# A change to a kernel

A Trainium2 kernel in Tile for eight cores. Each change is traced through the code before it is run; then its result is given, and at the end why.

## The inputs

From the reference program:

~~~python
D_MODEL = 1024
BATCH = 1
SEQ = 2048
DEPTH = 2
N_A = DEPTH // 2
N_B = DEPTH - N_A
RET_HEADS = 4
RET_QK_DIM = D_MODEL // RET_HEADS
RET_V_DIM = 2 * RET_QK_DIM
RET_V_TOTAL = RET_HEADS * RET_V_DIM
RET_CHUNK = 128
A_IN_WIDTH = 2 * D_MODEL + 2 * RET_V_TOTAL
SWA_HEAD_DIM = 64
SWA_Q_HEADS = D_MODEL // SWA_HEAD_DIM
SWA_KV_HEADS = SWA_Q_HEADS // 8
SWA_GROUP = SWA_Q_HEADS // SWA_KV_HEADS
SWA_Q_WIDTH = SWA_Q_HEADS * SWA_HEAD_DIM
KV_WIDTH = SWA_KV_HEADS * SWA_HEAD_DIM
WINDOW = 128
BLOCK = 128
REL_BUCKETS = 32
REL_MAX_DIST = 128
EPS = 1e-6
kernel_name = "yoco_retention_swa_sink_hybrid"
_drawn_inputs = setup_float32
def setup_float32(seed: int = 0) -> dict:
    key = jax.random.key(0)
    ks = jax.random.split(key, 13)
    def nrm(k, shape, scale):
        return jax.random.normal(k, shape, jnp.float32) * scale
    return {
        "x": nrm(ks[0], (BATCH, SEQ, D_MODEL), 1.0),
        "a_norm_g": 1.0 + nrm(ks[1], (N_A, D_MODEL), 0.02),
        "a_w_in": nrm(ks[2], (N_A, D_MODEL, A_IN_WIDTH), D_MODEL ** -0.5),
        "a_w_out": nrm(ks[3], (N_A, RET_V_TOTAL, D_MODEL), RET_V_TOTAL ** -0.5),
        "kv_norm_g": 1.0 + nrm(ks[4], (D_MODEL,), 0.02),
        "w_kv": nrm(ks[5], (D_MODEL, 2 * KV_WIDTH), D_MODEL ** -0.5),
        "k_norm_g": 1.0 + nrm(ks[6], (SWA_HEAD_DIM,), 0.02),
        "rel_bias": nrm(ks[7], (REL_BUCKETS, SWA_Q_HEADS), 0.5),
        "b_norm_g": 1.0 + nrm(ks[8], (N_B, D_MODEL), 0.02),
        "b_w_in": nrm(ks[9], (N_B, D_MODEL, 2 * SWA_Q_WIDTH), D_MODEL ** -0.5),
        "b_q_norm_g": 1.0 + nrm(ks[10], (N_B, SWA_HEAD_DIM), 0.02),
        "b_sinks": nrm(ks[11], (N_B, SWA_Q_HEADS), 1.0),
        "b_w_out": nrm(ks[12], (N_B, SWA_Q_WIDTH, D_MODEL), SWA_Q_WIDTH ** -0.5),
    }
def setup_float32(seed=0):
    import zlib
    import numpy as np
    out = dict(_drawn_inputs(seed))
    spreads = {}
    factors = {'kv_norm_g': 8.0, 'k_norm_g': 8.0, 'b_norm_g': 8.0, 'b_q_norm_g': 8.0, 'b_sinks': 56.228}
    for name, (base, spread) in spreads.items():
        noise = np.random.default_rng([zlib.crc32(name.encode()), seed]).standard_normal(out[name].shape)
        drawn = base * np.exp(spread * noise) if base else spread * noise
        out[name] = __import__('jax').numpy.asarray(drawn.astype(out[name].dtype))
    for name, factor in factors.items():
        out[name] = (out[name] * factor).astype(out[name].dtype)
    return out
def setup_inputs():
    return {k: jnp.asarray(v).astype(jnp.bfloat16) for k, v in setup_float32(0).items()}
~~~

## The kernel

This version passes the check below. Parts that the changes do not touch are left out, as marked.

~~~python
import math
import ml_dtypes
import numpy as np
import concourse.bass as bass
import concourse.tile as tile
from concourse import mybir
from concourse.masks import make_identity
from concourse.libnrt import CoreAddress, get_dma_mask_from_physical, logical_to_physical_core_id
from concourse.kernels.custom_comms.mesh import (
    tile_mesh_allgather_device,
)
BF = mybir.dt.bfloat16
F16 = mybir.dt.float16
F32 = mybir.dt.float32
ALU = mybir.AluOpType
AF = mybir.ActivationFunctionType
AX = mybir.AxisListType
GROUP = [list(range(8))]
# ... lines 19 to 24 stand in the diff
    angle = (1.0 / (np.float32(10000.0) ** np.linspace(0.0, 1.0, 128, dtype=np.float32))).astype(np.float32)
    pos = np.arange(2048, dtype=np.float32)[:, None]
    ang = (pos * angle).astype(np.float32).astype(np.float64)
    cs = np.stack([np.cos(ang), np.sin(ang)], 0)
    cs = cs.reshape(2, 8, 256, 128).transpose(1, 3, 0, 2)
    lg = np.log(1.0 - 2.0 ** (-5.0 - np.arange(4)))
    i = np.arange(256)
    qd = np.exp((i[None, :] + 1 - 128) * lg[:, None])
    ck = cs.astype(np.float16)
    cq = (cs[:, :, None] * qd[None, None, :, None, :]).astype(np.float16)
    pc = np.zeros((8, 128, NPC), np.float32)
    j = np.arange(128)
    for jt in range(2):
        for h in range(4):
            pc[:, :, jt * 4 + h] = np.exp((127 - (j + jt * 128)) * lg[h]) / 16.0
            pc[:, :, 8 + jt * 4 + h] = np.exp((255 - (j + jt * 128)) * lg[h])
    for c in range(8):
        pc[c, :, 16] = np.exp(256 * lg[c // 2])
    pc[0, :, 17] = BIG
    pc[:, 1:, 18] = 1.0
    sscale = [float(np.exp(128 * lg[h]) / 16.0) for h in range(4)]
    tri = (j[:, None] <= i[None, :]).astype(np.float16)
    m = np.arange(384)
    dist = 255 - m
    valid = (dist >= 0) & (dist < 128) & (m < 383)
    d = np.clip(dist, 0, 127)
    df = np.maximum(d, 1).astype(np.float32)
    large = 16 + (np.log(df / np.float32(16)) / np.float32(math.log(8.0)) * np.float32(16)).astype(np.int32)
    bucket = np.where(d < 16, d, np.minimum(large, 31))
    oh = np.zeros((33, 384), np.float32)
    for mm in range(384):
        if valid[mm]:
            oh[bucket[mm], mm] = -1.0
        else:
            oh[32, mm] = 1.0
    return ck, cq, pc, tri, oh.astype(ml_dtypes.bfloat16), sscale
def kernel(tc, ins, outs):
    nc = tc.nc
    x_d = ins["x"][0]
    win_d = ins["a_w_in"][0]
    wout_d = ins["a_w_out"][0]
    wkv_d = ins["w_kv"]
    wb_d = ins["b_w_in"][0]
    wbo_d = ins["b_w_out"][0]
    out_d = outs[0][0]
    ck_np, cq_np, pc_np, tri_np, oh_np, sscale = make_tables()
    ck_c = nc.inline_tensor(ck_np, name="ck_tab")
    cq_c = nc.inline_tensor(cq_np, name="cq_tab")
    pc_c = nc.inline_tensor(pc_np, name="pc_tab")
    tri_c = nc.inline_tensor(tri_np, name="tri_tab")
    oh_c = nc.inline_tensor(oh_np, name="oh_tab")
    flip_c = nc.inline_tensor(np.ascontiguousarray(np.eye(128, dtype=np.float16)[::-1]), name="flip_tab")
    with (
        tc.sbuf_pool(name="c1", bufs=1) as cp,
        tc.sbuf_pool(name="wts", bufs=1) as wp,
        tc.sbuf_pool(name="wk", bufs=1) as sp,
        tc.psum_pool(name="ps", bufs=1) as pp,
        tc.tile_pool(name="dr", bufs=1, space=bass.MemoryType.DRAM) as dp,
    ):
        def mm_ps(shape=(128, 512), dt=F32):
# ... lines 85 to 92 stand in the diff
        for rt in range(2):
            t = cp.tile([128, 1024], BF, name=f"xr{rt}")
            nc.sync.dma_start(out=t[:], in_=x_d[rt * 128:(rt + 1) * 128, :])
            xr.append(t)
        ga = cp.tile([128, 8], BF, name="ga")
        gkv = cp.tile([128, 8], BF, name="gkv")
        gb = cp.tile([128, 8], BF, name="gb")
        ident = cp.tile([128, 128], F16, name="ident")
        with nc.allow_non_contiguous_dma("small vectors"):
            nc.scalar.dma_start(out=ga[:], in_=ins["a_norm_g"][0].rearrange("(k p) -> p k", p=128))
        identb = cp.tile([128, 128], BF, name="identb")
        make_identity(nc, identb[:])
        nc.vector.tensor_copy(ident[:], identb[:])
        wk = []
        for kt in range(8):
            t = wp.tile([128, 1024], BF, name=f"wk{kt}", tag="k2", bufs=11)
            nc.sync.dma_start(out=t[:], in_=win_d[kt * 128:(kt + 1) * 128, 1024:2048])
            wk.append(t)
        def hold(load, after):
            if after is not None:
                tc.add_manual_dep(load.ins, after.ins.name,
                                  mybir.DependencyInfo(mybir.DependencyClass.Sync, mybir.DependencyReason.DATA),
                                  reason="the exchange takes the DMA queues first")
        def wcols(src, lo, after=None):
            t = wtile("w")
            hold(nc.sync.dma_start(out=t[:], in_=src[:, lo:lo + 512].rearrange("(k p) f -> p k f", p=128)), after)
            return t
        def wrows(src, g, after=None):
            t = wtile("w")
            hold(nc.sync.dma_start(out=t[:].rearrange("p a b -> p (a b)").rearrange("p (k f) -> p k f", k=4),
                                   in_=src[g * 512:(g + 1) * 512, :].rearrange("(k p) f -> p k f", p=128)), after)
            return t
        def alltoall(out, in_):
            with tc.collective(replica_groups=GROUP, shared_outs=[out[:]], sems=1) as cc:
                inc = cc.remote_dma_broadcast_einops(out[:], in_[:], remote_sem=cc.sems[0],
                                                     rearrange="R P S F -> S P R F")
                cc.wait_inc(cc.sems[0], inc, acquire=[out[:]])
            return cc.last_trigger
        pid = nc.sync.partition_id()
        ck = cp.tile([128, 2, 256], F16, name="ck")
        nc.sync.dma_start(out=ck[:], in_=ck_c[bass.ds(pid, 1)].rearrange("o p a b -> (o p) a b"))
        pc = cp.tile([128, NPC], F32, name="pc")
        nc.sync.dma_start(out=pc[:], in_=pc_c[bass.ds(pid, 1)].rearrange("o p a -> (o p) a"))
        wv = [wcols(win_d, 2048 + h * 512) for h in range(2)]
        tri = cp.tile([128, 256], F16, name="tri")
        nc.sync.dma_start(out=tri[:], in_=tri_c[:, :])
        relb = cp.tile([33, 16], BF, name="relb")
        nc.vector.memset(relb[:], BIG)
        nc.sync.dma_start(out=relb[0:32, :], in_=ins["rel_bias"][:, :])
        oh = cp.tile([33, 384], BF, name="oh")
        nc.sync.dma_start(out=oh[:], in_=oh_c[:, :])
        wv += [wcols(win_d, 2048 + h * 512) for h in range(2, 4)]
        with nc.allow_non_contiguous_dma("small vectors"):
            nc.sync.dma_start(out=gkv[:], in_=ins["kv_norm_g"][:].rearrange("(k p) -> p k", p=128))
            nc.sync.dma_start(out=gb[:], in_=ins["b_norm_g"][0].rearrange("(k p) -> p k", p=128))
            gq = cp.tile([128, 1], BF, name="gq")
            gk = cp.tile([128, 1], BF, name="gk")
            for hf in range(2):
                nc.sync.dma_start(out=gq[hf * 64:(hf + 1) * 64, :], in_=ins["b_q_norm_g"][0].unsqueeze(1))
                nc.sync.dma_start(out=gk[hf * 64:(hf + 1) * 64, :], in_=ins["k_norm_g"][:].unsqueeze(1))
            snk = cp.tile([128, 16], BF, name="snk")
            nc.sync.dma_start(out=snk[:], in_=ins["b_sinks"][:, :].to_broadcast([128, 16]))
        flip = cp.tile([128, 128], F16, name="flip")
        nc.sync.dma_start(out=flip[:], in_=flip_c[:, :])
        wkv = cp.tile([128, 8, 256], BF, name="wkv")
        nc.sync.dma_start(out=wkv[:], in_=wkv_d.rearrange("(k p) f -> p k f", p=128))
        cq = wp.tile([128, 4, 2, 256], F16, name="cq", tag="f4", bufs=8)
        nc.sync.dma_start(out=cq[:], in_=cq_c[bass.ds(pid, 1)].rearrange("o p h a b -> (o p) h a b"))
        gtb = cp.tile([16, 384], BF, name="gtb")
        gdr = dp.tile([16, 384], BF, name="gdr")
        nb = cp.tile([128, 16, 3, 128], BF, name="nb")
# ... lines 164 to 166 left out
        half = cp.tile([128, 16], F32, name="half")
        nc.gpsimd.memset(half[:], -0.5)
        wz = sp.tile([128, 512], BF, name="sqo", bufs=2)
        nc.vector.memset(wz[:], 0.0)
        wps = mm_ps()
        for k in range(5):
            nc.tensor.matmul(wps[:], wz[:, 0:128], wz[:], start=k == 0, stop=k == 4)
        def rstd_of(ss, n, name, eps=EPS):
            w = ss.shape[1]
            r = sp.tile([128, w], F32, name=name + "r", bufs=4)
            e = sp.tile([128, w], F32, name=name + "e", bufs=4)
            nc.gpsimd.tensor_scalar(e[:], ss[:], 1.0 / n, eps, op0=ALU.mult, op1=ALU.add)
            nc.gpsimd.tensor_tensor(r[:], e[:], half[:, 0:w], op=ALU.pow)
            return r
        def rope(ps, cst, dst):
            pr = sp.tile([128, 2, 256], F16, name="pr", tag="k1", bufs=6)
            nc.scalar.copy(pr[:], ps[:].rearrange("p (a b) -> p a b", a=2))
            t1 = sp.tile([128, 2, 256], F16, name="t1", tag="k1", bufs=6)
            t2 = sp.tile([128, 2, 256], F16, name="t2", tag="k1", bufs=6)
            nc.vector.tensor_tensor(t1[:], pr[:], cst[:, 0:1, :].to_broadcast([128, 2, 256]), op=ALU.mult)
            nc.vector.tensor_tensor(t2[:], pr[:], cst[:, 1:2, :].to_broadcast([128, 2, 256]), op=ALU.mult)
            nc.vector.tensor_tensor(dst[:, 0, :], t1[:, 0, :], t2[:, 1, :], op=ALU.subtract)
            nc.vector.tensor_tensor(dst[:, 1, :], t1[:, 1, :], t2[:, 0, :], op=ALU.add)
        with tc.manual_schedule(engines={mybir.EngineType.PE, mybir.EngineType.DVE}):
            gaf = wp.tile([128, 8, 128], F16, name="gaf", tag="k2", bufs=11)
            nc.vector.tensor_copy(gaf[:], ga[:].unsqueeze(2).to_broadcast([128, 8, 128]))
            xT = wp.tile([128, 8, 256], F16, name="xT", tag="f4", bufs=8)
            for rt in range(2):
                tp = tp_ps(dt=BF)
                for kt in range(8):
                    nc.tensor.transpose(tp[:, kt * 128:(kt + 1) * 128], xr[rt][:, kt * 128:(kt + 1) * 128], identb[:])
                for hf in range(2):
                    nc.vector.tensor_tensor(
                        xT[:, hf * 4:hf * 4 + 4, rt * 128:(rt + 1) * 128],
                        tp[:, hf * 512:(hf + 1) * 512].rearrange("p (k c) -> p k c", k=4),
                        gaf[:, hf * 4:hf * 4 + 4, :], op=ALU.mult)
            rx = []
            epsx = []
            kps = [mm_ps() for _ in range(4)]
            for kt in range(8):
                for h in range(4):
                    wv2 = wk[kt][:, h * 256:(h + 1) * 256].rearrange("p (f two) -> p two f", two=2)
                    for e in range(2):
                        nc.tensor.matmul(kps[h][:, e * 256:(e + 1) * 256], wv2[:, e, :], xT[:, kt, :],
                                         start=(kt == 0 and e == 0), stop=(kt == 7 and e == 1))
            kT = []
            for h in range(4):
                t = cp.tile([128, 2, 256], F16, name=f"kT{h}")
                rope(kps[h], ck[:], t)
                kT.append(t)
            pcs = cp.tile([128, 16], F32, name="pcs")
            pcv = pc[:, 0:16].rearrange("p (a b h) -> p b a h", a=2, b=2)
            psv = pcs[:].rearrange("p (a b h) -> p b a h", a=2, b=2)
            for rt in range(2):
                sq = wp.tile([128, 1024], BF, name="sqs", tag="k2", bufs=11)
                ss = sp.tile([128, 1], F32, name="ss", bufs=4)
                nc.scalar.activation(sq[:], xr[rt][:], AF.Square, accum_out=ss[:])
                ex = cp.tile([128, 1], F32, name=f"ex{rt}")
                nc.gpsimd.tensor_scalar(ex[:], ss[:], 1.0 / 1024.0, EPS, op0=ALU.mult, op1=ALU.add)
                r = cp.tile([128, 1], F32, name=f"rx{rt}")
                nc.gpsimd.tensor_tensor(r[:], ex[:], half[:, 0:1], op=ALU.pow)
                ep = cp.tile([128, 1], F32, name=f"epsx{rt}")
                nc.gpsimd.tensor_scalar(ep[:], ex[:], EPS, None, op0=ALU.mult)
                r2 = cp.tile([128, 1], F32, name=f"r2{rt}")
                nc.vector.reciprocal(r2[:], ex[:])
                nc.vector.tensor_scalar(psv[:, rt], pcv[:, rt], r2[:, 0:1], None, op0=ALU.mult)
# ... lines 233 to 235 left out
        gkvf = cp.tile([128, 8], F32, name="gkvf")
        nc.gpsimd.tensor_copy(gkvf[:], gkv[:])
        for kt in range(8):
            nc.gpsimd.tensor_scalar(wkvs[:, kt, :], wkv[:, kt, :], gkvf[:, kt:kt + 1], None, op0=ALU.mult)
        gbf = cp.tile([128, 8, 128], F16, name="gbf")
        nc.gpsimd.tensor_copy(gbf[:], gb[:].unsqueeze(2).to_broadcast([128, 8, 128]))
        gqf = cp.tile([128, 1], F32, name="gqf")
        nc.gpsimd.tensor_scalar(gqf[:], gq[:], -0.125, None, op0=ALU.mult)
        gkf = cp.tile([128, 1], F32, name="gkf")
        nc.gpsimd.tensor_copy(gkf[:], gk[:])
        vt = [wp.tile([128, 4, 512], F16, name=f"v{rt}", tag="f4", bufs=8) for rt in range(2)]
        krow = [wp.tile([128, 4, 256], F16, name=f"krow{rt}", tag="k2", bufs=11) for rt in range(2)]
        def v_head(h):
            for rt in range(2):
                ps = mm_ps()
                for kt in range(8):
                    nc.tensor.matmul(ps[:], xT[:, kt, rt * 128:(rt + 1) * 128], wv[h][:, kt, :],
                                     start=kt == 0, stop=kt == 7)
                nc.scalar.copy(vt[rt][:, h, :], ps[:])
        st = sp.tile([128, 8, 512], F16, name="S", tag="st", bufs=3)
        def k_rows(h):
            tp = tp_ps((128, 2, 2, 128))
            for rt in range(2):
                for e in range(2):
                    nc.tensor.transpose(tp[:, rt, e, :], kT[h][:, e, rt * 128:(rt + 1) * 128], ident[:])
            for rt in range(2):
                nc.vector.tensor_scalar(krow[rt][:, h, :], tp[:, rt].rearrange("p a b -> p (a b)"),
                                        pcs[:, 8 + rt * 4 + h:9 + rt * 4 + h], None, op0=ALU.mult)
        def s_head(h):
            for e in range(2):
                ps = mm_ps()
# ... lines 267 to 271 left out
        with tc.manual_schedule(engines={mybir.EngineType.PE}):
# ... lines 273 to 290 left out
            rcv = sp.tile([128, 8, 512], F16, name="R", tag="st", bufs=3)
# ... lines 292 to 295 left out
            for h in range(4):
                ps = mm_ps()
                w = wq[h // 2]
                for e in range(2):
                    for kt in range(8):
                        wv2 = w[:, kt, (h % 2) * 256:(h % 2 + 1) * 256].rearrange("p (f two) -> p two f", two=2)
                        nc.tensor.matmul(ps[:, e * 256:(e + 1) * 256], wv2[:, e, :], xT[:, kt, :],
                                         start=(kt == 0 and e == 0), stop=(kt == 7 and e == 1))
                t = cp.tile([128, 2, 256], F16, name=f"qT{h}")
                rope(ps, cq[:, h], t)
                qT.append(t)
            pre = sp.tile([128, 8, 512], F16, name="PRE", tag="st", bufs=3)
            nc.gpsimd.memset(pre[:, 0, :], 0.0)
            nc.vector.tensor_copy(pre[:, 1, :], rcv[:, 0, :])
            for c in range(1, 7):
                scan = nc.vector.scalar_tensor_tensor(pre[:, c + 1, :], pre[:, c, :], pc[:, 16:17], rcv[:, c, :],
                                               op0=ALU.mult, op1=ALU.add)
            sin = sp.tile([128, 8, 512], F16, name="SIN", tag="st", bufs=3)
            alltoall(sin, pre)
        def scores(h):
            ps = mm_ps()
# ... lines 317 to 320 left out
            t = cp.tile([128, 384], F16, name=f"sT{h}")
            nc.vector.scalar_tensor_tensor(t[:, 0:256], ps[:, 0:256], pcs[:, h:h + 1], tri[:], op0=ALU.mult, op1=ALU.mult)
            nc.vector.scalar_tensor_tensor(t[:, 256:384], ps[:, 256:384], pcs[:, 4 + h:5 + h], tri[:, 0:128],
                                           op0=ALU.mult, op1=ALU.mult)
# ... lines 325 to 327 left out
        toe = bass.AP(gap.tensor, gap.offset, [[1, 128], [384, 16], [1, 256]])
        hold(nc.sync.dma_start(out=nb[:, :, 0:2, :].rearrange("p h a b -> p h (a b)"), in_=toe), scan)
        wb = [wcols(wb_d, h * 512) for h in range(4)]
        wbo = [wrows(wbo_d, g) for g in range(2)]
        def w4(t):
            return t[:].rearrange("p a b -> p (a b)").rearrange("p (k f) -> p k f", k=4)
        sg = [wp.tile([128, 4, 512], F16, name=f"sg{rt}", tag="f4", bufs=8) for rt in range(2)]
        def gate_a(h, rt):
            ps = mm_ps()
            for kt in range(8):
                nc.tensor.matmul(ps[:], xT[:, kt, rt * 128:(rt + 1) * 128], wg[h][:, kt, :],
                                 start=kt == 0, stop=kt == 7)
            nc.scalar.activation(sg[rt][:, h, :], ps[:], AF.Silu, scale=rx[rt][:, 0:1])
        ogA = {}
        ogT = [wp.tile([128, 16, 128], F16, name=f"ogT{rt}", tag="f4", bufs=8) for rt in range(2)]
        def ret_mm(rt, h):
            ps = mm_ps()
            if rt == 0:
                nc.tensor.matmul(ps[:], sT[h][:, 0:128], vt[0][:, h, :], start=True, stop=False)
            else:
                nc.tensor.matmul(ps[:], sT[h][:, 128:256], vt[0][:, h, :], start=True, stop=False)
                nc.tensor.matmul(ps[:], sT[h][:, 256:384], vt[1][:, h, :], start=False, stop=False)
            for e in range(2):
                nc.tensor.matmul(ps[:], qT[h][:, e, rt * 128:(rt + 1) * 128], sin[:, h * 2 + e, :],
                                 start=False, stop=e == 1)
            sq = sp.tile([128, 512], BF, name="sqo", bufs=2)
            ss = sp.tile([128, 1], F32, name="sso", bufs=4)
            nc.scalar.activation(sq[:], ps[:], AF.Square, accum_out=ss[:])
            r = rstd_of(ss, 512.0, "ro", epsx[rt][:, 0:1])
            og = sp.tile([128, 512], F16, name="og", tag="k1", bufs=6)
            nc.vector.scalar_tensor_tensor(og[:], ps[:], r[:, 0:1], sg[rt][:, h, :], op0=ALU.mult, op1=ALU.mult)
            ogA[rt, h] = og
        def ret_t(rt, h):
            og = ogA[rt, h]
            tp = tp_ps((128, 512))
            for c in range(4):
                nc.tensor.transpose(tp[:, c * 128:(c + 1) * 128], og[:, c * 128:(c + 1) * 128], ident[:])
            nc.scalar.copy(ogT[rt][:, h * 4:h * 4 + 4, :], tp[:].rearrange("p (k c) -> p k c", k=4))
        x1 = [None, None]
        ssx = [None, None]
        def w_out(rt, n):
# ... lines 369 to 375 stand in the diff
            cs = slice(n * 512, (n + 1) * 512)
            nc.vector.tensor_tensor(x1[rt][:, cs], y[:], xr[rt][:, cs], op=ALU.add)
            sq = sp.tile([128, 512], BF, name="sqo", bufs=2)
            nc.scalar.activation(sq[:], x1[rt][:, cs], AF.Square, accum_out=ssx[rt][n][:])
        kbuf = cp.tile([128, 4, 128], F16, name="kbuf")
        vbuf = cp.tile([128, 4, 2, 65], F16, name="vbuf")
        nc.gpsimd.memset(vbuf[:, :, :, 64:65], 2.0)
        nc.gpsimd.memset(kbuf[:, 2, 0:1], 0.0)
        hb = cp.tile([128, 256], F16, name="hb")
# ... lines 385 to 422 stand in the diff
                nc.scalar.copy(vbuf[:, 3, :, 0:64], vv)
# ... lines 424 to 439 stand in the diff
            else:
# ... lines 441 to 495 stand in the diff
            for t2 in range(2):
                t = tg * 2 + t2
# ... lines 498 to 534 stand in the diff
                    c = g * 2 + t2
# ... lines 536 to 557 stand in the diff
            oall, recv = gather["out"][rt * 2 + n], gather["cc"].sems[rt * 2 + n]
            dst = out_d.rearrange("(r t p) f -> p r t f", r=8, t=2)[:, :, rt, n * 512:(n + 1) * 512]
            for arm in tc.SwitchCoreId([mybir.EngineType.Pool, mybir.EngineType.SP], n=128):
                r = arm.logical % 8
                root = arm.logical - r
                phys = [logical_to_physical_core_id(root + k, arm.node_id_4) for k in range(8)]
                masks = [get_dma_mask_from_physical(p, phys[0]) for p in phys]
                to = CoreAddress.from_physical(phys[0])
                gather["cc"].remote_dma(oall[:, r, :], ob[:], remote_sem=recv, pid=to.pnc, routing_id=to.rid,
                                        dma_engine_mask=masks[r])
                if r == 0:
# ... lines 569 to 666 stand in the diff
                scores(h)
                gate_a(h, 0)
            for h in range(4):
                ret_mm(1, h)
            for h in range(4):
                ret_t(1, h)
                ret_mm(0, h)
            w_out(1, 0)
            ret_t(0, 0)
            ret_t(0, 1)
            ret_t(0, 2)
# ... lines 678 to 696 stand in the diff
~~~

## The check

Each version is built for the chip and then run in the instruction-level simulator with its race detector on. The run must end, and the outputs must be finite and agree with the reference within bounds. A version can fail by a data race, a semaphore race, a deadlock, NaN or inf, wrong values, a read of memory that it has not written, or a refusal by the build. The simulator fills memory that was never written with NaN and refuses most reads of bytes that still belong to an earlier tile. Tile gives a tile its slot at its first write; tiles of one tag take their slots in the order in which the code first writes them, while other ready work may be reordered; a deadlock over slots is found when the kernel is built. The race detector takes semaphore waits and drains, with what follows from them, as order. Queue order serves between TensorE's matmuls and transposes, except in the row-tile case below; on another engine it does not order a compute instruction's write after an earlier compute instruction's read, whatever the distance. It also counts as data races, when nothing orders them, two engines on one PSUM bank and 32-partition quadrant, reads included; two matmuls from different row tiles of one tiling mode into one bank and quadrant; and two Pool instructions in which different Q7 cores both read or both write the same 16 partitions, the cores being counted from each operand's start partition. A wait on an engine's compute instruction covers its earlier compute instructions. Most reads of SBUF or PSUM bytes last written under another tensor's name are refused, padding included.

## Change 1, to the kernel above

~~~diff
--- before.py
+++ after.py
@@ -19,6 +19,19 @@
 EPS = 1e-6
 BIG = 1e30
 NPC = 19
+ORDER = """
+QA10 KV1 KVV1 NX KS1 QB10 QA11 XN QS10 NT0 QR10 XK QB11 XB KV0 KP1 KN1 QP10 QS11 KT1 QA00 QR11 QP11 QB00
+KVV0 KS0 KP0 KE1 QN10 QN11 QA01 KN0 QT1 QS00 RAW00 KT0 QR00 QE1* KE0 QB01 HALO AS0 RAW01 QS01 AS1 TT00 QP00
+GA11 EX00 TT01 EX01 GB11 TT03 TT02 QR01 EX03 TT11 EX02 TT12 TH11 AS2 EX11 QP01 EX12 GA10 TT10 AT0 TT13 QN00
+AS3 TT20 GB10 TT22 EX13 EX10 QN01 TT21 TT23 EX20 PT0* EX21 ST11 QT0 AT1 TH10 EX22 QE0 TT30 EX23 HIN PT1*
+GA00 TT32 EX32 AS4 ST10 AT2 EX30 TT31 TT33 AV0 GB00 TT40 ON0 EX31 TT42 AS5 EX33 EX40 TT43 OG0 PT2* TT41 TT51
+AV1 AT3 GA01 ON1 AO0 EX43 TH00 TT50 PT3 OG1 AV2 EX42 GB01 EX41 EX51 OT0 AO1 AT4 ON2 ST00 TT52 EX50 TH01 TT53
+AV3 OT1 ON3 B100 OG2 ST01 AS6 EX52 PT4* AO2 B101 TT60 EX53 OG3 TT61 AS7 AV4 TT63 TT62 OT2 EX60 AO3 B102 AT5
+EX61 B110 ON4 OT3 EX63 TT70 EX62 OG4 TT71 TT72 TT73 EX70 PT5 B103 AT6 B111 EX71 EX72 AV5 EX73 OB10 ON5 AT7
+B112 PT6* AV6 B113 ON6 SD10 AO4 OG5 PT7* AV7 AO5 OT4 B010 OB11 OT5 OG6 ON7 AO6 OG7* SD11 B011 AO7 OT6* B012
+OT7* B013 OB01 B000 B001 B002 B003 SD01 OB00 SD00
+"""
+BANKS = {"q10": 1, "q11": 2, "q00": 0, "q01": 1, "g10": 1, "g11": 2, "g00": 2, "g01": 0, "b10": 2, "b11": 0, "b00": 2, "b01": 0}
 def input_shard_spec():
     return {"x": (None, ("core_a", "core_b", "hbm"), None)}
 def make_tables():
@@ -85,8 +98,8 @@
             return pp.tile(list(shape), dt, name="mm", bufs=4)
         def tp_ps(shape=(128, 1024), dt=F16):
             return pp.tile(list(shape), dt, name="tp", bufs=2)
-        def y_ps():
-            return pp.tile([128, 512], F32, name="yp", bufs=2)
+        def y_ps(tag):
+            return pp.tile([128, 512], F32, name=tag, bufs=1)
         def wtile(name):
             return wp.tile([128, 8, 512], BF, name=name, tag="w", bufs=7)
         xr = []
@@ -369,7 +382,7 @@
             if n == 0:
                 x1[rt] = wp.tile([128, 1024], F32, name=f"x1_{rt}", tag="f4", bufs=8)
                 ssx[rt] = [sp.tile([128, 1], F32, name=f"ssx{k}", bufs=2) for k in range(2)]
-            y = y_ps()
+            y = y_ps(("ya", "yb")[n])
             for k in range(16):
                 nc.tensor.matmul(y[:], ogT[rt][:, k, :], w4(wo[k // 4])[:, k % 4, n * 512:(n + 1) * 512],
                                  start=k == 0, stop=k == 15)
@@ -385,38 +398,58 @@
         nc.gpsimd.memset(hb[:, 0:1], 0.0)
         xbT = [None, None]
         xkT = [None, None]
-        xns = [None, None]
-        kvs = [None, None]
-        kns = [None, None]
-        def norm_x(rt):
+        live = {}
+        def bank(name):
+            tag = BANKS[name]
+            return mm_ps() if tag == 0 else y_ps(("ya", "yb")[tag - 1])
+        def copy_on(vec, out, in_):
+            if vec:
+                nc.vector.tensor_copy(out, in_)
+            else:
+                nc.scalar.copy(out, in_)
+        def NX(vec):
             ss = sp.tile([128, 1], F32, name="ss", bufs=4)
-            nc.gpsimd.tensor_tensor(ss[:], ssx[rt][0][:], ssx[rt][1][:], op=ALU.add)
-            r = rstd_of(ss, 1024.0, "ra")
+            nc.gpsimd.tensor_tensor(ss[:], ssx[0][0][:], ssx[0][1][:], op=ALU.add)
+            live["nx"] = rstd_of(ss, 1024.0, "ra")
+        def XN(vec, rt=0):
             xn = wp.tile([128, 1024], F16, name="xn", tag="k2", bufs=11)
             for n in range(2):
                 nc.vector.tensor_scalar(xn[:, n * 512:(n + 1) * 512], x1[rt][:, n * 512:(n + 1) * 512],
-                                        r[:, 0:1], None, op0=ALU.mult)
-            xns[rt] = xn
-        def norm_t(rt):
+                                        live["nx"][:, 0:1], None, op0=ALU.mult)
+            live["xn"] = xn
+        def NT(vec, rt):
             tp = tp_ps()
             for kt in range(8):
-                nc.tensor.transpose(tp[:, kt * 128:(kt + 1) * 128], xns[rt][:, kt * 128:(kt + 1) * 128], ident[:])
-            tpv = tp[:].rearrange("p (k c) -> p k c", k=8)
-            xb = cp.tile([128, 8, 128], F16, name=f"xbT{rt}")
-            nc.vector.tensor_tensor(xb[:], tpv, gbf[:], op=ALU.mult)
-            xk = wp.tile([128, 8, 128], F16, name="xkT", tag="k2", bufs=11)
-            nc.scalar.copy(xk[:], tpv)
-            xbT[rt] = xb
-            xkT[rt] = xk
-        def kv_mm(rt):
+                nc.tensor.transpose(tp[:, kt * 128:(kt + 1) * 128], live["xn"][:, kt * 128:(kt + 1) * 128], ident[:])
+            live["nt"] = tp[:].rearrange("p (k c) -> p k c", k=8)
+        def XB(vec, rt=0):
+            xbT[rt] = cp.tile([128, 8, 128], F16, name=f"xbT{rt}")
+            nc.vector.tensor_tensor(xbT[rt][:], live["nt"], gbf[:], op=ALU.mult)
+        def XK(vec, rt=0):
+            xkT[rt] = wp.tile([128, 8, 128], F16, name="xkT", tag="k2", bufs=11)
+            copy_on(vec, xkT[rt][:], live["nt"])
+        def norm1():
+            ss = sp.tile([128, 1], F32, name="ss", bufs=4)
+            nc.gpsimd.tensor_tensor(ss[:], ssx[1][0][:], ssx[1][1][:], op=ALU.add)
+            live["nx"] = rstd_of(ss, 1024.0, "ra")
+            XN(0, 1)
+            NT(0, 1)
+            XB(0, 1)
+            XK(0, 1)
+        def KV(vec, rt):
             ps = mm_ps()
             for kt in range(8):
                 nc.tensor.matmul(ps[:, 0:256], xkT[rt][:, kt, :], wkvs[:, kt, :], start=kt == 0, stop=kt == 7)
+            live["kv", rt] = ps
+        def KS(vec, rt):
             sqk = sp.tile([128, 128], BF, name="sqk", bufs=2)
             ssk = sp.tile([128, 2], F32, name="ssk", bufs=2)
             for g in range(2):
-                nc.scalar.activation(sqk[:, g * 64:(g + 1) * 64], ps[:, g * 64:(g + 1) * 64], AF.Square,
+                nc.scalar.activation(sqk[:, g * 64:(g + 1) * 64], live["kv", rt][:, g * 64:(g + 1) * 64], AF.Square,
                                      accum_out=ssk[:, g:g + 1])
+            live["ks", rt] = ssk
+        def KVV(vec, rt):
+            ps = live["kv", rt]
             vv = ps[:, 128:256].rearrange("p (g d) -> p g d", g=2)
             if rt == 1:
                 nc.scalar.activation(hb[:, 128:256], ps[:, 128:256], AF.Copy, scale=pc[:, 18:19])
@@ -424,16 +457,21 @@
             else:
                 nc.scalar.copy(vbuf[:, 0, :, 0:64], vv)
                 nc.scalar.activation(vbuf[:, 2, :, 0:64], vv, AF.Copy, scale=pc[:, 18:19])
-            kvs[rt] = (ps, rstd_of(ssk, 64.0, "rk"))
-        def k_n(rt):
-            ps, rk = kvs[rt]
+        def KP(vec, rt):
+            live["kp", rt] = rstd_of(live["ks", rt], 64.0, "rk")
+        def KN(vec, rt):
+            ps, rk = live["kv", rt], live["kp", rt]
             kn = sp.tile([128, 128], F16, name="kn", bufs=2)
             for g in range(2):
-                nc.vector.tensor_scalar(kn[:, g * 64:(g + 1) * 64], ps[:, g * 64:(g + 1) * 64], rk[:, g:g + 1], None, op0=ALU.mult)
-            kns[rt] = kn
-        def k_t(rt):
+                nc.vector.tensor_scalar(kn[:, g * 64:(g + 1) * 64], ps[:, g * 64:(g + 1) * 64], rk[:, g:g + 1], None,
+                                        op0=ALU.mult)
+            live["kn", rt] = kn
+        def KT(vec, rt):
             tk = tp_ps((128, 128))
-            nc.tensor.transpose(tk[:], kns[rt][:], ident[:])
+            nc.tensor.transpose(tk[:], live["kn", rt][:], ident[:])
+            live["kt", rt] = tk
+        def KE(vec, rt):
+            tk = live["kt", rt]
             if rt == 1:
                 nc.vector.tensor_scalar(hb[:, 1:128], tk[:, 1:128], gkf[:, 0:1], None, op0=ALU.mult)
                 nc.vector.tensor_scalar(kbuf[:, 3, :], tk[:], gkf[:, 0:1], None, op0=ALU.mult)
@@ -441,55 +479,74 @@
                 nc.vector.tensor_scalar(kbuf[:, 2, 1:128], tk[:, 1:128], gkf[:, 0:1], None, op0=ALU.mult)
                 nc.vector.tensor_scalar(kbuf[:, 0, :], tk[:], gkf[:, 0:1], None, op0=ALU.mult)
         hall = wp.tile([128, 8, 256], F16, name="hall", tag="f4", bufs=8)
-        def halo():
+        def HALO(vec):
             tile_mesh_allgather_device(tc, hall[:], hb[:], "R p f -> S p R f", replica_groups=GROUP)
+        def HIN(vec):
             nc.gpsimd.tensor_copy(kbuf[:, 1, :], hall[:, bass.ds(prev, 1), 0:128].rearrange("p o f -> p (o f)"))
             nc.gpsimd.tensor_copy(vbuf[:, 1, :, 0:64],
                                   hall[:, bass.ds(prev, 1), 128:256].rearrange("p o (g d) -> p (o g) d", g=2))
-        qps = {}
         qns = [None, None]
         qTb = [None, None]
         sgb = [None, None]
-        def q_mm(rt, n):
-            ps = mm_ps() if rt == 1 else y_ps()
-            for kt in range(8):
-                nc.tensor.matmul(ps[:], xbT[rt][:, kt, :], wb[n][:, kt, :], start=kt == 0, stop=kt == 7)
+        def proj(kind, rt, n, w, k0):
+            if k0 == 0:
+                live[kind, rt, n] = bank(f"{kind}{rt}{n}")
+            ps = live[kind, rt, n]
+            for kt in range(k0, k0 + 4):
+                nc.tensor.matmul(ps[:], xbT[rt][:, kt, :], wb[w][:, kt, :], start=kt == 0, stop=kt == 7)
+        def QA(vec, rt, n):
+            proj("q", rt, n, n, 0)
+        def QB(vec, rt, n):
+            proj("q", rt, n, n, 4)
+        def GA(vec, rt, n):
+            proj("g", rt, n, 2 + n, 0)
+        def GB(vec, rt, n):
+            proj("g", rt, n, 2 + n, 4)
+        def QS(vec, rt, n):
             sq = sp.tile([128, 512], BF, name="sqo", bufs=2)
-            nc.scalar.activation(sq[:], ps[:], AF.Square)
+            nc.scalar.activation(sq[:], live["q", rt, n][:], AF.Square)
+            live["qs", rt, n] = sq
+        def QR(vec, rt, n):
             ssq = sp.tile([128, 8], F32, name="ssq", bufs=2)
-            nc.vector.tensor_reduce(ssq[:], sq[:].rearrange("p (h d) -> p h d", h=8), axis=AX.X, op=ALU.add)
-            qps[rt, n] = (ps, rstd_of(ssq, 64.0, "rq"))
-        def q_n(rt, n):
-            ps, rq = qps[rt, n]
-            if n == 0:
+            nc.vector.tensor_reduce(ssq[:], live["qs", rt, n][:].rearrange("p (h d) -> p h d", h=8), axis=AX.X,
+                                    op=ALU.add)
+            live["qr", rt, n] = ssq
+        def QP(vec, rt, n):
+            live["qp", rt, n] = rstd_of(live["qr", rt, n], 64.0, "rq")
+        def RAW(vec, rt, n):
+            raw = sp.tile([128, 512], F16, name="qraw", tag="k1", bufs=6)
+            copy_on(vec, raw[:], live["q", rt, n][:])
+            live["raw", rt, n] = raw
+        def QN(vec, rt, n):
+            ps = live.get(("raw", rt, n), live["q", rt, n])
+            if qns[rt] is None:
                 qns[rt] = wp.tile([128, 8, 2, 64], F16, name="qn", tag="k2", bufs=11)
             nc.vector.tensor_tensor(qns[rt][:, :, n, :], ps[:].rearrange("p (h d) -> p h d", h=8),
-                                    rq[:].unsqueeze(2).to_broadcast([128, 8, 64]), op=ALU.mult)
-        def q_t(rt):
+                                    live["qp", rt, n][:].unsqueeze(2).to_broadcast([128, 8, 64]), op=ALU.mult)
+        def QT(vec, rt):
             tp = tp_ps()
             for t in range(8):
                 nc.tensor.transpose(tp[:, t * 128:(t + 1) * 128], qns[rt][:, t].rearrange("p a d -> p (a d)"), flip[:])
+            live["qt", rt] = tp
+        def QE(vec, rt):
             q = wp.tile([128, 8, 128], F16, name="qTb", tag="k2", bufs=11)
-            nc.vector.tensor_scalar(q[:], tp[:].rearrange("p (k c) -> p k c", k=8), gqf[:, 0:1], None, op0=ALU.mult)
+            tp = live["qt", rt][:].rearrange("p (k c) -> p k c", k=8)
+            if vec:
+                nc.scalar.activation(q[:], tp, AF.Copy, scale=gqf[:, 0:1])
+            else:
+                nc.vector.tensor_scalar(q[:], tp, gqf[:, 0:1], None, op0=ALU.mult)
             qTb[rt] = q
-        gps = {}
-        def gate_mm(rt, n, k0=0, k1=8):
-            if k0 == 0:
-                gps[rt, n] = mm_ps() if rt == 1 else y_ps()
-            for kt in range(k0, k1):
-                nc.tensor.matmul(gps[rt, n][:], xbT[rt][:, kt, :], wb[2 + n][:, kt, :], start=kt == 0, stop=kt == 7)
-        def gate_s(rt, n):
-            if n == 0:
+        def TH(vec, rt, n):
+            th = sp.tile([128, 512], F16, name="th", tag="k1", bufs=6)
+            nc.scalar.activation(th[:], live["g", rt, n][:], AF.Tanh, scale=0.5)
+            live["th", rt, n] = th
+        def ST(vec, rt, n):
+            if sgb[rt] is None:
                 sgb[rt] = wp.tile([128, 1024], F16, name="sgb", tag="k2", bufs=11)
-            th = sp.tile([128, 512], F16, name="th", tag="k1", bufs=6)
-            nc.scalar.activation(th[:], gps[rt, n][:], AF.Tanh, scale=0.5)
-            nc.vector.scalar_tensor_tensor(sgb[rt][:, n * 512:(n + 1) * 512], th[:], 1.0, gps[rt, n][:],
-                                           op0=ALU.add, op1=ALU.mult)
-        p_s = {}
-        pT_s = {}
-        ogB = {}
+            nc.vector.scalar_tensor_tensor(sgb[rt][:, n * 512:(n + 1) * 512], live["th", rt, n][:], 1.0,
+                                           live["g", rt, n][:], op0=ALU.add, op1=ALU.mult)
         oTB = {}
-        def a_s(i):
+        def AS(vec, i):
             rt, tg = 1 - i // 4, i % 4
             pss = [mm_ps() for _ in range(2)]
             ks = 2 if rt == 1 else 0
@@ -498,37 +555,40 @@
                 for g in range(2):
                     nc.tensor.matmul(pss[g][:, t2 * 256:(t2 + 1) * 256], qTb[rt][g * 64:(g + 1) * 64, t, :],
                                      kbuf[g * 64:(g + 1) * 64, ks:ks + 2, :], start=True, stop=True)
-            nm = sp.tile([128, 4], F32, name="nm", bufs=3)
-            for t2 in range(2):
-                for g in range(2):
-                    h = g * 8 + tg * 2 + t2
-                    c = g * 2 + t2
-                    s = sp.tile([128, 256], F32, name="sc", bufs=5)
-                    nc.vector.tensor_tensor_reduce(
-                        s[:], pss[g][:, t2 * 256:(t2 + 1) * 256],
-                        nb[:, h, 1 - rt:3 - rt, :].rearrange("p a b -> p (a b)"), 1.0, BIG,
-                        ALU.add, ALU.min, nm[:, c:c + 1])
-                    p = sp.tile([128, 256], F16, name="pe", bufs=12)
-                    nc.scalar.activation(p[:], s[:], AF.Exp, bias=nm[:, c:c + 1], scale=-1.0)
-                    p_s[i, c] = p
-        def a_t(i):
+            live["as", i] = pss
+            live["nm", i] = sp.tile([128, 4], F32, name="nm", bufs=3)
+        def TT(vec, i, k):
+            rt, tg = 1 - i // 4, i % 4
+            t2, g = k // 2, k % 2
+            h, c = g * 8 + tg * 2 + t2, g * 2 + t2
+            s = sp.tile([128, 256], F32, name="sc", bufs=5)
+            nc.vector.tensor_tensor_reduce(
+                s[:], live["as", i][g][:, t2 * 256:(t2 + 1) * 256],
+                nb[:, h, 1 - rt:3 - rt, :].rearrange("p a b -> p (a b)"), 1.0, BIG,
+                ALU.add, ALU.min, live["nm", i][:, c:c + 1])
+            live["tt", i, k] = s
+        def EX(vec, i, k):
+            c = (k % 2) * 2 + k // 2
+            p = sp.tile([128, 256], F16, name="pe", bufs=12)
+            nc.scalar.activation(p[:], live["tt", i, k][:], AF.Exp, bias=live["nm", i][:, c:c + 1], scale=-1.0)
+            live["ex", i, c] = p
+        def AT(vec, i):
             pT = tp_ps((128, 4, 2, 128))
             for t2 in range(2):
                 for g in range(2):
                     c = g * 2 + t2
                     for kt in range(2):
-                        nc.tensor.transpose(pT[:, c, kt, :], p_s[i, c][:, kt * 128:(kt + 1) * 128], flip[:])
+                        nc.tensor.transpose(pT[:, c, kt, :], live["ex", i, c][:, kt * 128:(kt + 1) * 128], flip[:])
+            live["at", i] = pT
+        def PT(vec, i):
             pTs = wp.tile([128, 4, 2, 128], F16, name="pTs", tag="k2", bufs=11)
-            if i in (0, 2, 5, 7):
-                nc.vector.tensor_copy(pTs[:], pT[:])
-            else:
-                nc.scalar.copy(pTs[:], pT[:])
-            pT_s[i] = pTs
-        def a_v(i):
-            rt, tg = 1 - i // 4, i % 4
-            pTs = pT_s[i]
+            copy_on(not vec, pTs[:], live["at", i][:])
+            live["pt", i] = pTs
+        def AV(vec, i):
+            rt = 1 - i // 4
+            pTs = live["pt", i]
             ks = 2 if rt == 1 else 0
-            po = y_ps()
+            po = y_ps("ya")
             pov = po[:, 0:260].rearrange("p (c d) -> p c d", c=4)
             for g in range(2):
                 for t2 in range(2):
@@ -536,22 +596,30 @@
                     for kt in range(2):
                         nc.tensor.matmul(pov[:, c, :], pTs[:, c, kt, :], vbuf[:, ks + kt, g, :],
                                          start=kt == 0, stop=kt == 1)
+            live["av", i] = pov
+        def ON(vec, i):
+            pov = live["av", i]
             rd = sp.tile([128, 4], F32, name="rd", bufs=2)
             nc.vector.reciprocal(rd[:], pov[:, :, 64])
             on = sp.tile([128, 4, 64], F16, name="on", bufs=2)
             nc.vector.tensor_tensor(on[:], pov[:, :, 0:64], rd[:].unsqueeze(2).to_broadcast([128, 4, 64]), op=ALU.mult)
+            live["on", i] = on
+        def OG(vec, i):
+            rt, tg = 1 - i // 4, i % 4
             og = sp.tile([128, 2, 128], F16, name="ogb", bufs=2)
-            nc.vector.tensor_tensor(og[:].rearrange("p a b -> p (a b)").rearrange("p (a b) -> p a b", a=2),
-                                    on[:].rearrange("p (g t) d -> p g (t d)", g=2),
-                                    sgb[rt][:].rearrange("p (g f) -> p g f", g=2)[:, :, tg * 128:(tg + 1) * 128],
-                                    op=ALU.mult)
-            ogB[i] = og
-        def a_o(i):
+            (nc.vector if vec else nc.gpsimd).tensor_tensor(
+                og[:].rearrange("p a b -> p (a b)").rearrange("p (a b) -> p a b", a=2),
+                live["on", i][:].rearrange("p (g t) d -> p g (t d)", g=2),
+                sgb[rt][:].rearrange("p (g f) -> p g f", g=2)[:, :, tg * 128:(tg + 1) * 128], op=ALU.mult)
+            live["og", i] = og
+        def AO(vec, i):
             tp = tp_ps((128, 2, 128))
             for g in range(2):
-                nc.tensor.transpose(tp[:, g, :], ogB[i][:, g, :], ident[:])
+                nc.tensor.transpose(tp[:, g, :], live["og", i][:, g, :], ident[:])
+            live["ao", i] = tp
+        def OT(vec, i):
             oT = sp.tile([128, 2, 128], F16, name="oTb", bufs=8)
-            nc.scalar.copy(oT[:], tp[:])
+            copy_on(vec, oT[:], live["ao", i][:])
             oTB[i] = oT
         gather = {}
         def send(rt, n, ob):
@@ -569,98 +637,29 @@
                     gather["cc"].wait_inc(recv, sum(bin(m).count("1") for m in masks), acquire=[oall[:]])
                     nc.sync.dma_start(out=dst, in_=oall[:])
         acc = {}
-        def b_mm(rt, n, tgs):
-            if tgs[0] == 0:
-                acc[rt, n] = mm_ps() if rt == 0 else y_ps()
-            ps = acc[rt, n]
-            for tg in tgs:
-                for g in range(2):
-                    nc.tensor.matmul(ps[:], oTB[(1 - rt) * 4 + tg][:, g, :], w4(wbo[g])[:, tg, n * 512:(n + 1) * 512],
-                                     start=tg == 0 and g == 0, stop=tg == 3 and g == 1)
-        def b_out(rt, n):
+        def B(vec, rt, n, tg):
+            if tg == 0:
+                acc[rt, n] = bank(f"b{rt}{n}")
+            for g in range(2):
+                nc.tensor.matmul(acc[rt, n][:], oTB[(1 - rt) * 4 + tg][:, g, :],
+                                 w4(wbo[g])[:, tg, n * 512:(n + 1) * 512],
+                                 start=tg == 0 and g == 0, stop=tg == 3 and g == 1)
+        def OB(vec, rt, n):
             ob = sp.tile([128, 512], BF, name="ob", tag="k1", bufs=6)
             nc.vector.tensor_tensor(ob[:], acc[rt, n][:], x1[rt][:, n * 512:(n + 1) * 512], op=ALU.add)
-            send(rt, n, ob)
-        def tail_stages():
-            for q4 in range(4):
-                nc.vector.tensor_scalar(nb[:, q4 * 4:q4 * 4 + 4, 2, 1:128], nb[:, q4 * 4:q4 * 4 + 4, 0, 1:128],
-                                        pc[:, 17:18], None, op0=ALU.add)
-            for hk in (0, 2):
-                nc.vector.tensor_scalar(nb[:, :, hk, 0], snk[:], -1.0, None, op0=ALU.mult)
-            norm_x(0)
-            norm_t(0)
-            q_n(1, 0)
-            gate_mm(1, 0)
-            gate_s(1, 0)
-            kv_mm(0)
-            q_n(1, 1)
-            q_mm(0, 0)
-            k_n(0)
-            q_t(1)
-            q_mm(0, 1)
-            k_t(0)
-            gate_mm(1, 1, 0, 4)
-            q_n(0, 0)
-            a_s(0)
-            gate_mm(1, 1, 4, 8)
-            gate_s(1, 1)
-            q_n(0, 1)
-            a_s(1)
-            q_t(0)
-            a_t(0)
-            a_s(2)
-            gate_mm(0, 0, 0, 4)
-            a_t(1)
-            a_s(3)
-            gate_mm(0, 0, 4, 8)
-            a_v(0)
-            gate_s(0, 0)
-            a_t(2)
-            a_s(4)
-            gate_mm(0, 1, 0, 4)
-            a_v(1)
-            a_o(0)
-            a_t(3)
-            a_s(5)
-            gate_mm(0, 1, 4, 8)
-            a_v(2)
-            gate_s(0, 1)
-            a_o(1)
-            a_t(4)
-            a_s(6)
-            b_mm(1, 0, (0,))
-            a_v(3)
-            b_mm(1, 0, (1,))
-            a_o(2)
-            a_t(5)
-            a_s(7)
-            b_mm(1, 0, (2,))
-            a_v(4)
-            a_o(3)
-            a_t(6)
-            b_mm(1, 0, (3,))
-            b_out(1, 0)
-            a_v(5)
-            b_mm(1, 1, (0, 1))
-            a_o(4)
-            a_t(7)
-            b_mm(1, 1, (2, 3))
-            b_out(1, 1)
-            a_v(6)
-            b_mm(0, 0, (0,))
-            b_mm(0, 1, (0,))
-            a_o(5)
-            a_v(7)
-            b_mm(0, 0, (1,))
-            b_mm(0, 1, (1,))
-            a_o(6)
-            b_mm(0, 0, (2,))
-            a_o(7)
-            b_mm(0, 1, (2,))
-            b_mm(0, 0, (3,))
-            b_out(0, 0)
-            b_mm(0, 1, (3,))
-            b_out(0, 1)
+            live["ob", rt, n] = ob
+        def SD(vec, rt, n):
+            send(rt, n, live["ob", rt, n])
+        stages = dict(NX=NX, XN=XN, NT=NT, XB=XB, XK=XK, KV=KV, KS=KS, KVV=KVV, KP=KP, KN=KN, KT=KT, KE=KE,
+                      HALO=HALO, HIN=HIN, QA=QA, QB=QB, GA=GA, GB=GB, QS=QS, QR=QR, QP=QP, RAW=RAW, QN=QN, QT=QT,
+                      QE=QE, TH=TH, ST=ST, AS=AS, TT=TT, EX=EX, AT=AT, PT=PT, AV=AV, ON=ON, OG=OG, AO=AO, OT=OT,
+                      B=B, OB=OB, SD=SD)
+        def run(names):
+            for name in names:
+                base = name.rstrip("*")
+                kind = base.rstrip("0123456789")
+                stages[kind](name.endswith("*"), *[int(d) for d in base[len(kind):]])
+        early, late = ORDER.split("HALO")
         with tc.manual_schedule(engines={mybir.EngineType.PE}):
             for h in range(4):
                 gate_a(h, 1)
@@ -678,19 +677,21 @@
             w_out(1, 1)
             ret_t(0, 3)
             w_out(0, 0)
-            norm_x(1)
-            norm_t(1)
+            norm1()
             w_out(0, 1)
-            kv_mm(1)
-            q_mm(1, 0)
-            q_mm(1, 1)
-            k_n(1)
-            k_t(1)
-            halo()
-        with tc.manual_schedule(engines={mybir.EngineType.PE, mybir.EngineType.DVE}):
+        with tc.manual_schedule(engines={mybir.EngineType.PE, mybir.EngineType.DVE, mybir.EngineType.Activation}):
+            for q4 in range(4):
+                nc.vector.tensor_scalar(nb[:, q4 * 4:q4 * 4 + 4, 2, 1:128], nb[:, q4 * 4:q4 * 4 + 4, 0, 1:128],
+                                        pc[:, 17:18], None, op0=ALU.add)
+            for hk in (0, 2):
+                nc.vector.tensor_scalar(nb[:, :, hk, 0], snk[:], -1.0, None, op0=ALU.mult)
+            warm = sp.tile([128, 1], F32, name="warm", bufs=1)
+            nc.scalar.activation(warm[:], half[:, 0:1], AF.Exp)
+            run(early.split())
+            HALO(0)
             oalls = [sp.tile([128, 8, 512], BF, name=f"oall{k}", tag="st", bufs=3) for k in range(3)]
             oalls.append(wtile("oall3"))
             gather["out"] = oalls
             with tc.collective(replica_groups=GROUP, shared_outs=[o[:] for o in oalls], sems=4) as cc:
                 gather["cc"] = cc
-                tail_stages()
+                run(late.split())
~~~

### Trace

1. Hunks in order.
 - `ORDER`, `BANKS`: a stage list, and a map from projection and output accumulators to `mm` (0), `ya` (1) or `yb` (2).
 - `y_ps(tag)`: tag `yp` with bufs=2 becomes `ya` and `yb` with bufs=1 each. `w_out` takes `("ya","yb")[n]`.
 - `norm_x`, `norm_t`, `kv_mm`, `k_n`, `k_t`, `halo` and `q_*` split into NX, XN, NT, XB, XK, KV, KS, KVV, KP, KN, KT, KE, HALO, HIN, QA..QE. New tile `qraw` is in tag `k1`.
 - Gates become GA, GB, TH, ST. Attention becomes AS, TT, EX, AT, PT, AV, ON, OG, AO, OT, with OG on Pool unless starred.
 - `b_mm` and `b_out` become B, OB, SD. `run` parses names.
 - The last block is manual on PE, DVE and Activation, adds `warm`, and runs `early`, HALO, then `late` in the collective.

2. Does the parser reach the right arguments? `base.rstrip("0123456789")` turns `B100` into kind `B` with (1,0,0), `KVV1` into `KVV` with (1), `TT03` into `TT` with (0,3), and `NX` into no arguments. `QE1*` loses the star and passes vec=True. `HALO` occurs once, so `early, late = ORDER.split("HALO")` yields two parts. Every base has a `stages` entry, and all twelve `BANKS` keys used by `bank(f"{kind}{rt}{n}")` exist. This closes.

3. Is every value in `live` traced before its use?
 - First: `norm1()` sets `xkT[1]` and `xbT[1]` before QA10 and KV1. NX, XN, NT0, XK, XB run before KV0 and QA00. KS1, KP1, KN1, KT1, KE1 are in that order, and so are the rt=0 ones.
 - QS10, QR10, QP10, QN10 and QS11, QR11, QP11, QN11 precede QT1, then QE1*. AS0 follows and needs `kbuf` 2 and 3, from KE0 and KE1.
 - Middle: EX10, EX11, EX12, EX13 all precede AT1. QN00 and QN01 precede QT0, then QE0. HIN precedes AS4, which reads `kbuf` 0:2. ST11 and ST10 precede OG0. ST00 and ST01 precede OG4.
 - Last: OT4 precedes B010, OT5 precedes B011, OT6* precedes B012, OT7* precedes B013, and all four precede B000 to B003. OB01 precedes SD01 and OB00 precedes SD00.
 No name is read early.

4. PSUM total: `mm` 4, `tp` 2, `ya` 1, `yb` 1 make eight 2 KiB banks, the full PSUM. The Trainium skill page on PSUM gives eight banks per partition, so it fits exactly.

5. Can `ya` or `yb`, each with one slot, close a cycle in the manual order?
 - `ya`: w_out(1,0), w_out(0,0), q10, q01, g10, AV0 to AV7. q10's readers QS10 and QN10 come before QA01. q01's readers RAW01 and QS01 come before GA10. g10's readers TH10 and ST10 come before AV0. Each ON(i) precedes AV(i+1): ON0 before AV1, ON3 before AV4, ON6 before AV7.
 - `yb`: w_out(1,1), w_out(0,1), q11, g11, g00, b10, b00. QN11 is before GA11, ST11 before GA00, ST00 before B100, OB10 before B000.
 Every reader is listed ahead of the next writer, so no wait points backwards.

6. The `mm` tag, four slots, first writes: KV1, KV0, q00, AS0 (2), AS1 (2), AS2..AS5, g01, AS6, AS7, b11, b01.
 - At AS0, KN1 and KN0 are already listed, so their two are free. q00 is freed by QS00 and RAW00, since QN00 takes `live.get(("raw", rt, n), ...)`; both are listed before AS0, so AS0 and AS1 find four free slots.
 - AS2 needs AS0's pair: TT00, TT01, TT03, TT02 precede it. AS3 follows TT13. AS4 follows TT23. AS5 follows TT33.
 - GA01 follows TT41, the last read of AS4. AS6 follows TT53 and ST01. AS7 uses two free slots. B110 follows TT62. B010 follows TT73.
 No cycle.

7. The `tp` tag, two slots: NT0, KT1, QT1, KT0, AT0, QT0, AT1, AT2, AT3, AO0, AO1, AT4, AO2, AO3, AT5, AT6, AT7, AO4..AO7. KE1 precedes QT1, while XK and XB precede KT0. QE1* and KE0 precede AT0. PT0* precedes AT1. QE0 and PT1* precede AT2. PT2* precedes AT3. PT3 and OT0 precede AO1. PT5 and OT3 precede AT6, so AT7 is the second live tile. PT6* precedes AO4 and PT7* precedes AO5. OT4 and OT5 precede AO6. Closed.

8. SBUF rings.
 - `sc`, 5 slots: counting TT up and EX down, the peak is 4, at TT22, TT23, TT51, TT50, TT62 and TT73.
 - `nm`, 3 slots: at TT20 nm0 is finished by EX02. At TT51 nm3 is finished by EX33. At TT70 nm5 is finished by EX53. Two are live at most.
 - `pe`, 12 slots: peak 6, before AT0 and before AT1.
 - `on`, 2 slots: ON2 and ON3 live before OG2. ON5 and ON6 live before OG5. ON7 comes after OG6.
 - `ogb`, 2 slots: AO5 frees OG5's and AO6 frees OG6's before OG7*.
 - `sqo`, 2: each QR follows its QS before the third QS. `ssq`, 2: QP10 and QP11 precede QR00.
 - `k1`, 6: qraw00, qraw01, th11, th10 are at most four together, and later th and ob tiles follow released ones.
 - `k2`, 11: eight old `wk` tiles are dead, and xn, xkT, qn, qTb, sgb, pTs stay below 11.
 - `oTb`: eight tiles in eight slots. `rq` tiles: four in four.

9. Pool runs outside the manual set. Could a Pool step be pulled into a cycle? QP, KP, NX, HIN and OG depend only on items listed earlier, by steps 3 and 8, and their consumers are later. The list with Pool included remains a topological order.

10. OG on Pool: operands `on`, `sgb`, `og` are all SBUF F16 from partition 0. The Trainium skill bars GPSIMD from PSUM, and ON already moved the data out of `pov`. Cores keep their own 16 partitions, and writes to `ogb` from OG6 (Pool) and OG7 (DVE) are different tiles. DVE's ON to Pool's OG is a tracked dependency. Legal.

11. New ACT operands: QE1* uses `AF.Copy, scale=gqf[:, 0:1]`, a [128,1] F32 pointer operand, giving the same product as `tensor_scalar` with `gqf`. Output F16 goes to SBUF. RAW copies q in F16; q has size of order 8 per unit-norm row, far inside F16, and QN then scales it. `warm` reads `half`, which the Pool memset wrote, and nobody reads `warm`. Closed.

12. Accumulation flags: QA/QB and GA/GB split one group over time, with `start=kt == 0` and `stop=kt == 7`. Does another group's start hit the same bank between? Each tile owns a bank, and QA11, KV1 and AS tiles are in others. B's four calls likewise start only at tg 0 and g 0. AV's four column groups finish one after another, so clearing the bank's bits leaves finished data intact. Row tiles: AS writes g=0 and g=1 into separate banks `pss[0]` and `pss[1]`, and a reused bank waits for its TT readers, which themselves wait for the matmuls.

13. HALO and HIN: `hb` gets column 0 from the memset, 1:128 from KE1, 128:256 from KVV1, all before HALO. HIN's Pool reads of `hall` now sit inside the collective that runs `late`. They are plain tracked reads of an allgather output; `hall` is a separate f4 tile from the `oalls`. `prev` is in left-out lines but was already used the same way. The implementation of the collective is not printed.

14. Send order is indices 2, 3, 1, 0 instead of 2, 3, 0, 1. Each index has its own `oall` and its own semaphore, `sems[rt * 2 + n]`, and all cores follow the same list, so no wait can be met by another transfer. `ob` stays held through its remote DMA; four tiles fit six slots.

15. Weighing: the riskiest accesses are the one-slot `ya` and `yb` banks, g10's use of q01's bank included. They close by ON(i) before AV(i+1), by OB10 before B000, and by `RAW01 QS01` before GA10. No printed line yields a race, a read of unwritten memory or a wrong value. Remaining doubt lies in how the builder handles Activation in the manual set around HALO and the collective. The forecast is a pass.

Verdict before the run: it passes the check (chance of passing: 86 in 100).

### Result

The version passed the check.

## Why change 1 passed

A near version read memory that it had not written, or went out of bounds:

~~~text
concourse.bass_interp.WorkerFailure: Worker process crashed during simulation: 1 (exit code 1), 2 (exit code 1), 3 (exit code 1), 4 (exit code 1), 5 (exit code 1), 7 (exit code 1), 8 (exit code 1)
Worker 1 raised RuntimeError: Attempt to read data for sbuf tensor nb_178 (id: 37) accessed memory that's partially uninitialized
(The other workers' errors are in this exception's `raised`, and on stderr.)
~~~

From that version to this one:

~~~diff
--- before.py
+++ after.py
@@ -681,4 +681,9 @@
             w_out(0, 1)
         with tc.manual_schedule(engines={mybir.EngineType.PE, mybir.EngineType.DVE, mybir.EngineType.Activation}):
+            for q4 in range(4):
+                nc.vector.tensor_scalar(nb[:, q4 * 4:q4 * 4 + 4, 2, 1:128], nb[:, q4 * 4:q4 * 4 + 4, 0, 1:128],
+                                        pc[:, 17:18], None, op0=ALU.add)
+            for hk in (0, 2):
+                nc.vector.tensor_scalar(nb[:, :, hk, 0], snk[:], -1.0, None, op0=ALU.mult)
             warm = sp.tile([128, 1], F32, name="warm", bufs=1)
             nc.scalar.activation(warm[:], half[:, 0:1], AF.Exp)
~~~

What broke in the near version is `nb`, part of whose fill moved. The old `tail_stages()` began with the two `nb` loops. The diff deletes that function and writes the loops again ahead of `run(early.split())`.

The DMA through `toe` writes only `nb[:, :, 0:2, :]`. Plane 2 is written in columns 1:128 by the first loop, from plane 0 plus `pc[:, 17:18]`, and in column 0 by `nb[:, :, hk, 0]` at hk=2.

`TT` reads `nb[:, h, 1 - rt:3 - rt, :]`. For i=0 to 3, rt=1, that is planes 0 and 1. For i=4 to 7, rt=0, it is planes 1 and 2. Without the loops plane 2 is unwritten, so the first bad read is likely TT40, the first `TT4` in `ORDER`. The message fits: `nb_178` is "partially uninitialized". It does not name the instruction.

The lines that differ are exactly these two loops, and with them the run passes. The rule, that unwritten memory may as a rule not be read, comes from the check and the message. The loops do a second job: at hk=0 they replace what the DMA left in column 0 of plane 0 with the negated sink. Lost alone, that would leave written but wrong bytes (not run).

On a chip. No chip run of this version is shown, and a pass in the simulator leaves that open.

The trace in hindsight. The forecast was right. These recounts hold: `sc` peaks at 4 of 5, `pe` at 6 of 12, and the eight PSUM banks fit. Steps 5 to 8, on the order of stages against slots, carried the forecast.

The trace left the real risk untested. Step 1 reports that the last block "adds `warm`" and omits the moved `nb` loops. Step 3 follows the names in `live`, but `nb` is not one of them, so its plane 2 was never traced to a writer.

Step 13 rested on `prev`, defined in left-out lines. The pass settles, for the simulator only, the doubt in step 15 about Activation in the manual set.

To carry over. When a function that mixed setup writes with stage calls is dissolved into a stage list, find the new place of each setup write, and check every slice the stages read (here `nb` plane 2 for rt=0) against its writers.
